# A change to a kernel

A Trainium2 kernel in Tile for eight cores. Each change is traced through the code before it is run; then its result is given, and at the end why.

## The inputs

From the reference program:

~~~python
D_MODEL = 1024
BATCH = 1
SEQ = 1024
DEPTH = 1
CHUNK = 64
D_MIX = D_MODEL
RWKV_HEADS = 8
RWKV_HEAD_DIM = 64
RWKV_WIDTH = RWKV_HEADS * RWKV_HEAD_DIM
DECAY_RANK = 64
A_RANK = 64
GATE_RANK = 128
GN_EPS = 64e-5
ATTN_HEADS = 8
ATTN_HEAD_DIM = 64
ATTN_WIDTH = ATTN_HEADS * ATTN_HEAD_DIM
IDX_HEADS = 8
IDX_DIM = 64
MAX_TOPK = 256
Q_BLOCK = 64
REL_BUCKETS = 32
REL_MAX_DISTANCE = 128
D_FF = 4 * D_MODEL
PLE_DIM = 256
NORM_EPS = 1e-6
LN_EPS = 1e-6
NEG_INF = -1e30
RWKV_SPLITS = (RWKV_WIDTH, DECAY_RANK, RWKV_WIDTH, RWKV_WIDTH, A_RANK, GATE_RANK)
RWKV_COLS = sum(RWKV_SPLITS)
DSA_SPLITS = (ATTN_WIDTH, ATTN_WIDTH, ATTN_WIDTH, IDX_HEADS * IDX_DIM, IDX_DIM, IDX_HEADS)
DSA_COLS = sum(DSA_SPLITS)
IN_COLS = RWKV_COLS + DSA_COLS
kernel_name = 'hybrid_rwkv7_dsa_stream_block'
_drawn_inputs = setup_float32
def setup_float32(seed: int = 0) -> dict:
    key = jax.random.key(0)
    ks = iter(jax.random.split(key, 32))
    nrm = lambda shape, s: jax.random.normal(next(ks), shape, jnp.float32) * s
    gain = lambda shape: 1.0 + nrm(shape, 0.05)
    H, N = RWKV_HEADS, RWKV_HEAD_DIM
    return {
        'x': nrm((BATCH, SEQ, D_MODEL), 1.0),
        'p': nrm((DEPTH, BATCH, SEQ, PLE_DIM), 1.0),
        'w_in': nrm((DEPTH, D_MODEL, IN_COLS), D_MODEL ** -0.5),
        'shift_mu': jax.random.uniform(next(ks), (DEPTH, RWKV_COLS), jnp.float32),
        'rwkv_w0': nrm((DEPTH, RWKV_WIDTH), 1.0) - 1.0,
        'rwkv_w2': nrm((DEPTH, DECAY_RANK, RWKV_WIDTH), 0.5 * DECAY_RANK ** -0.5),
        'rwkv_a0': nrm((DEPTH, RWKV_WIDTH), 0.1),
        'rwkv_a2': nrm((DEPTH, A_RANK, RWKV_WIDTH), 0.5 * A_RANK ** -0.5),
        'rwkv_g2': nrm((DEPTH, GATE_RANK, RWKV_WIDTH), GATE_RANK ** -0.5),
        'rwkv_k_k': 0.85 + nrm((DEPTH, RWKV_WIDTH), 0.05),
        'rwkv_k_a': 1.0 + nrm((DEPTH, RWKV_WIDTH), 0.05),
        'rwkv_r_k': nrm((DEPTH, H, N), 0.1),
        'rwkv_ln_g': gain((DEPTH, RWKV_WIDTH)),
        'rwkv_ln_b': nrm((DEPTH, RWKV_WIDTH), 0.02),
        'idx_k_ln_g': gain((DEPTH, IDX_DIM)),
        'idx_k_ln_b': nrm((DEPTH, IDX_DIM), 0.02),
        'rel_bias': nrm((REL_BUCKETS, ATTN_HEADS), 0.5),
        'w_out': nrm((DEPTH, D_MIX, D_MODEL), D_MIX ** -0.5),
        'w_ffn1': nrm((DEPTH, D_MODEL, D_FF), D_MODEL ** -0.5),
        'w_ffn2': nrm((DEPTH, D_FF, D_MODEL), D_FF ** -0.5),
        'w_ple': nrm((DEPTH, PLE_DIM, D_MODEL), PLE_DIM ** -0.5),
        'w_ple_gate': nrm((DEPTH, D_MODEL, D_MODEL), D_MODEL ** -0.5),
        'norm_mix_pre': gain((DEPTH, D_MODEL)),
        'norm_mix_post': gain((DEPTH, D_MODEL)),
        'norm_ffn_pre': gain((DEPTH, D_MODEL)),
        'norm_ffn_post': gain((DEPTH, D_MODEL)),
        'norm_ple_pre': gain((DEPTH, D_MODEL)),
        'norm_ple_post': gain((DEPTH, D_MODEL)),
    }
def setup_float32(seed=0):
    import zlib
    import numpy as np
    out = dict(_drawn_inputs(seed))
    spreads = {}
    factors = {'rwkv_k_k': 19.687,
     'rwkv_ln_b': 4.167,
     'idx_k_ln_g': 2.935,
     'idx_k_ln_b': 19.26,
     'norm_ple_pre': 5.697}
    for name, (base, spread) in spreads.items():
        noise = np.random.default_rng([zlib.crc32(name.encode()), seed]).standard_normal(out[name].shape)
        drawn = base * np.exp(spread * noise) if base else spread * noise
        out[name] = __import__('jax').numpy.asarray(drawn.astype(out[name].dtype))
    for name, factor in factors.items():
        out[name] = (out[name] * factor).astype(out[name].dtype)
    return out
def setup_inputs():
    return {k: jnp.asarray(v).astype(jnp.bfloat16) for k, v in setup_float32(0).items()}
~~~

## The kernel

This version passes the check below. Parts that the changes do not touch are left out, as marked.

~~~python
import math
from contextlib import ExitStack
import ml_dtypes
import numpy as np
import concourse.bass as bass
from concourse import mybir
F32 = mybir.dt.float32
BF = mybir.dt.bfloat16
ACT = mybir.ActivationFunctionType
ALU = mybir.AluOpType
AX = mybir.AxisListType
GROUPS = [list(range(8))]
NEG = -1e30
N_BISECT = 16
# ... lines 15 to 22 left out
    return np.where(rel > 0, 16, 0) + np.where(n < 8, n, large)
def _consts():
    i = np.arange(128)
    s, t = i[:, None], i[None, :]
    ident = (s == t).astype(np.float32)
    mask_a = np.concatenate([s < t, s <= t, s < t, s <= t], 1).astype(np.float32)
    mask_l = (t < s).astype(np.float32)
    blk = np.stack([i < 64, i >= 64], 1).astype(np.float32)
    flip = (s + t == 127).astype(np.float32)
    cb = np.concatenate([ident, mask_a, mask_l, blk, flip], 1)
    u = np.arange(384) - 255
    oh = (np.arange(32)[:, None] == _bucket(u)[None, :]).astype(np.float32)
    oh[15] -= 1.0
    q, k = np.arange(1024)[:, None], np.arange(1024)[None, :]
    causal = np.where(k < (q // 64 + 1) * 64, 0.0, NEG)
    return [a.astype(ml_dtypes.bfloat16) for a in (cb, oh, causal)]
_OFF = {
    "wB1": 0, "wC1": 17408, "kv_all": 0, "wout": 33792, "wf1_0": 50176, "wf1_1": 66560, "wf1_2": 82944,
# ... lines 41 to 68 stand in the diff
    V, A, P, T, SP = nc.vector, nc.scalar, nc.gpsimd, nc.tensor, nc.sync
    es = ExitStack()
    x_in = ins["x"]
    out = outs[0]
    def mm(o, l, r, start=True, stop=True, **kw):
        return T.matmul(o, lhsT=l, rhs=r, start=start, stop=stop, **kw)
    pid_sp = SP.partition_id()
    pid_p = P.partition_id()
    pool = es.enter_context(tc.sbuf_pool(name="sb", bufs=1))
    class _Tiles:
        def tile(self, shape, dt, name, tag=None, bufs=1):
            kw = dict(tag=tag) if tag else {}
            return pool.tile(list(shape), dt, name=name, bufs=bufs, offset=_OFF[tag or name], **kw)
    keep = win = mid = tail = wout_p = wf1_p = _Tiles()
    ps = es.enter_context(tc.psum_pool(name="ps", bufs=1))
    def big(name):
        return ps.tile([128, 2, 512], F32, tag="big", bufs=2, name=name)
    def small(name, shape=(128, 512), dt=F32, tag="s"):
        return ps.tile(list(shape), dt, tag=tag, bufs=2 if tag == "s" else 1, name=name)
# ... lines 88 to 103 left out
    xb = keep.tile([128, 1024], BF, name="xb")
    xh = mid.tile([1, 1024], BF, name="xh")
    SP.dma_start(out=xb[:], in_=x_in[0, bass.ds(pid_sp * 128, 128), :])
    SP.dma_start(out=xh[:], in_=x_in[0, bass.ds((pid_sp * 128 + 1023) % 1024, 1), :])
    cb = keep.tile([128, cb_np.shape[1]], BF, name="cb")
    A.dma_start(out=cb[:], in_=nc.inline_tensor(cb_np, name="cb_c")[:, :])
    prn_ = mid.tile([8, 128], BF, name="prn_")
    A.dma_start(out=prn_[:], in_=ins["norm_mix_pre"][0].rearrange("(a b) -> a b", b=128))
    iln = mid.tile([128, 2, 64], BF, name="iln")
    A.dma_start(out=iln[:, 0, :], in_=ins["idx_k_ln_g"][0].partition_broadcast(128))
    A.dma_start(out=iln[:, 1, :], in_=ins["idx_k_ln_b"][0].partition_broadcast(128))
    ident = cb[:, 0:128]
    mask_a = cb[:, 128:640]
    mask_l = cb[:, 640:768]
    blk = cb[:, 768:770]
    flip = cb[:, 770:898]
# ... lines 120 to 127 left out
    prme = mid.tile([30, 128], BF, name="prme")
# ... lines 129 to 131 left out
    prm = mid.tile([20, 128], BF, name="prm")
# ... lines 133 to 135 left out
    tab = mid.tile([32, 8], BF, name="tab")
# ... lines 137 to 145 left out
    mhalf = keep.tile([128, 16], F32, name="mhalf")
    V.memset(mhalf[:], -0.5)
    warm = mid.tile([128, 1], F32, name="warm")
    A.activation(out=warm[:], in_=mhalf[:, 0:1], func=ACT.Exp)
    onesq = keep.tile([128, 128], BF, name="onesq")
    V.memset(onesq[:], 1.0)
    one11 = mid.tile([1, 1], BF, name="one11")
    V.memset(one11[:], 1.0)
    flag8 = mid.tile([1, 8], F32, name="flag8")
    V.memset(flag8[:], 1.0)
    V.memset(flag8[:, 0:1], 0.0)
    pw = mid.tile([128, N_BISECT + 2], F32, name="pw")
    for i in range(N_BISECT + 2):
        V.memset(pw[:, i:i + 1], 2.0 ** -i)
    qiZ = mid.tile([128, 8, 128], BF, name="qiZ")
    V.memset(qiZ[:], 0.0)
    rm = mid.tile([128, 4, 128], BF, name="rm")
    V.memset(rm[:], 1.0)
    V.memset(rm[:, :, 0:1], 0.0)
    madd = mid.tile([128, 1152], BF, name="madd")
    V.memset(madd[:, 0:128], 0.0)
    flag = mid.tile([1, 1], F32, name="flag")
    P.tensor_copy(out=flag[:], in_=flag8[:, bass.ds(pid_p, 1)])
    Hs = mid.tile([64, 8, 64], F32, name="Hs")
    V.memset(Hs[:, 0, :], 0.0)
    def heat(n, tag="s"):
        o = small("heat", tag=tag)
        for _ in range(n):
            mm(o[:], ident, mask_a)
    junk = mid.tile([128, 1024], BF, name="junk")
    def rstd(ss, n, width, eps, parts=128):
        v = keep.tile([128, 8], F32, tag="rsv", bufs=3, name="rsv")
        V.tensor_scalar(out=v[0:parts, 0:width], in0=ss, scalar1=1.0 / n, scalar2=eps, op0=ALU.mult, op1=ALU.add)
        r = keep.tile([128, 8], F32, tag="rsr", bufs=3, name="rsr")
        P.tensor_tensor(out=r[0:parts, 0:width], in0=v[0:parts, 0:width], in1=mhalf[0:parts, 0:width], op=ALU.pow)
        return r
    pn1 = mid.tile([128, 8], F32, name="pn1")
    pp1 = small("pp1", (128, 8), BF)
    T.transpose(pp1[:], prn_[:], ident[0:8, 0:8])
    V.tensor_copy(out=pn1[:], in_=pp1[:])
    sel = mid.tile([128, 128], F32, name="sel")
    V.tensor_copy(out=sel[:], in_=ident)
    ssx = mid.tile([128, 1], F32, name="ssx")
    A.activation(out=junk[:], in_=xb[:], func=ACT.Square, accum_out=ssx[:])
    ptv = small("ptv", (8, 384), tag="s")
    mm(ptv[:], tab[:], oh[:])
    tv = mid.tile([8, 384], BF, name="tv")
    A.copy(out=tv[:], in_=ptv[:])
    scr = es.enter_context(tc.tile_pool(name="scr", bufs=1, space=bass.MemoryType.DRAM)).tile([8, 384], BF, name="scr_t")
    SP.dma_start(out=scr[:], in_=tv[:])
    heat(9)
    ssh = mid.tile([1, 1], F32, name="ssh")
    junk1 = mid.tile([1, 1024], BF, name="junk1")
    V.tensor_tensor_reduce(out=junk1[:], in0=xh[:], in1=xh[:], scale=1.0, scalar=0.0, op0=ALU.mult, op1=ALU.add, accum_out=ssh[:])
    rsh = rstd(ssh[:], 1024, 1, 1e-6, parts=1)
    rs1 = rstd(ssx[:], 1024, 1, 1e-6)
    hb = mid.tile([128, 1024], BF, name="hb")
    V.tensor_scalar(out=hb[:], in0=xb[:], scalar1=rs1[:, 0:1], scalar2=None, op0=ALU.mult)
    hh = mid.tile([1, 1024], BF, name="hh")
    V.tensor_scalar(out=hh[:], in0=xh[:], scalar1=rsh[0:1, 0:1], scalar2=flag[:, 0:1], op0=ALU.mult, op1=ALU.mult)
    hT = mid.tile([128, 8, 129], BF, name="hT")
    pt = small("pt", (128, 8, 128), BF)
    for kt in range(8):
        T.transpose(pt[:, kt, :], hb[:, kt * 128:(kt + 1) * 128], ident)
    V.tensor_tensor(out=hT[:, 0:5, 1:129], in0=pt[:, 0:5, :], in1=pn1[:, 0:5].unsqueeze(2).to_broadcast([128, 5, 128]), op=ALU.mult)
    for kt in range(5, 8):
        A.activation(out=hT[:, kt, 1:129], in_=pt[:, kt, :], func=ACT.Copy, scale=pn1[:, kt:kt + 1])
    ph = small("ph", (128, 8))
    for kt in range(8):
        mm(ph[:, kt:kt + 1], hh[:, kt * 128:(kt + 1) * 128], one11[:])
    V.tensor_tensor(out=hT[:, :, 0], in0=ph[:], in1=pn1[:], op=ALU.mult)
    pq = small("pq", (128, 4, 128), tag="o")
    pki = small("pki", (128, 72), tag="o2")
    for kt in range(8):
        mm(pki[:], hT[:, kt, 1:129], wA[:, kt, 512:584], start=kt == 0, stop=kt == 7)
    st6 = mid.tile([128, 6], F32, name="st6")
    V.bn_stats(out=st6[:], in_=pki[:, 0:64])
    mv = mid.tile([128, 2], F32, name="mv")
    V.bn_aggr(out=mv[:], in_=st6[:])
    rki = rstd(mv[:, 1:2], 1.0, 1, 1e-6)
    for j in range(2):
        for kt in range(8):
            mm(pq[:, j, :], wA[:, kt, j * 128:(j + 1) * 128], hT[:, kt, 1:129], start=kt == 0, stop=kt == 7)
    prmT = keep.tile([128, 30], F32, name="prmT")
    ppe = small("ppe", (128, 30), BF)
    T.transpose(ppe[:], prme[:], ident[0:30, 0:30])
    V.tensor_copy(out=prmT[:], in_=ppe[:])
    omu = mid.tile([128, 14], F32, name="omu")
    V.tensor_scalar(out=omu[:], in0=prmT[:, 0:14], scalar1=-1.0, scalar2=1.0, op0=ALU.mult, op1=ALU.add)
    hpar = mid.tile([128, 16], F32, name="hpar")
# ... lines 236 to 242 stand in the diff
    A.activation(out=sg[:], in_=pki[:, 64:72], func=ACT.Sign)
    kn = mid.tile([128, 64], F32, name="kn")
    V.tensor_scalar(out=kn[:], in0=pki[:, 0:64], scalar1=mv[:, 0:1], scalar2=rki[:, 0:1], op0=ALU.subtract, op1=ALU.mult)
    V.tensor_tensor(out=kn[:], in0=kn[:], in1=iln[:, 0, :], op=ALU.mult)
    kn2 = mid.tile([128, 2, 64], BF, name="kn2")
    V.tensor_tensor(out=kn2[:], in0=kn[:].unsqueeze(1).to_broadcast([128, 2, 64]), in1=iln[:, 1:2, :].to_broadcast([128, 2, 64]), op=ALU.add)
    pkT = small("pkT", (128, 128), BF)
    T.transpose(pkT[:], kn2[:].rearrange("p a b -> p (a b)"), ident)
    kiT = mid.tile([128, 128], BF, name="kiT")
    kiT_copy = V.tensor_copy(out=kiT[:], in_=pkT[:])
    dg = mid.tile([128, 8, 128], BF, name="dg")
    for h in range(8):
        V.tensor_scalar(out=dg[:, h, :], in0=ident, scalar1=sg[:, h:h + 1], scalar2=None, op0=ALU.mult)
    for j in range(2, 4):
        for kt in range(8):
            mm(pq[:, j, :], wA[:, kt, j * 128:(j + 1) * 128], hT[:, kt, 1:129], start=kt == 0, stop=kt == 7)
    for i in range(2):
        A.activation(out=qiZ[64 * i:64 * i + 64, :, :].rearrange("p (j i) t -> p j i t", i=2)[:, :, i, :], in_=pq[64 * i:64 * i + 64, :, :], func=ACT.Copy, scale=0.125)
    ki_all = mid.tile([128, 8, 128], BF, name="ki_all")
    with tc.collective(replica_groups=GROUPS, shared_outs=[ki_all[:]], sems=1) as cc:
        (sm,) = cc.sems
        inc = cc.remote_dma_broadcast_einops(ki_all[:], kiT[:], remote_sem=sm, repeat="R p f -> S p R f")
        cc.wait_inc(sm, inc, acquire=[ki_all[:]])
# ... lines 266 to 271 left out
    w2a2 = mid.tile([128, 512], BF, name="w2a2")
    g2 = mid.tile([128, 512], BF, name="g2")
    SP.dma_start(out=w2a2[0:64, :], in_=ins["rwkv_w2"][0])
    SP.dma_start(out=w2a2[64:128, :], in_=ins["rwkv_a2"][0])
    cmask = mid.tile([128, 1024], BF, name="cmask")
    SP.dma_start(out=cmask[:], in_=nc.inline_tensor(cm_np, name="cm_c")[bass.ds(pid_sp * 128, 128), :])
    wdma(wC1[:, :, 512:1024], w_in[:, :, 2304:2816])
    SP.dma_start(out=g2[:], in_=ins["rwkv_g2"][0])
    wdma(wC2[:], w_in[:, :, 2816:3328])
    wdma(wC1[:, :, 0:512], w_in[:, :, 1792:2304])
    prow(prm, 16, 4, ins["rwkv_r_k"][0].rearrange("h n -> (h n)"))
    prow(prm, 0, 8, ins["norm_ffn_pre"][0])
    prow(prm, 8, 8, ins["norm_ple_pre"][0])
    lng = mid.tile([128, 2, 512], BF, name="lng")
    P.dma_start(out=lng[:, 0, :], in_=ins["rwkv_ln_g"][0].partition_broadcast(128))
    P.dma_start(out=lng[:, 1, :], in_=ins["rwkv_ln_b"][0].partition_broadcast(128))
    zs = mid.tile([128, 6, 128], BF, name="zs")
# ... lines 289 to 294 left out
    def z_group(idxs, pz):
        for n, m in enumerate(idxs):
            for (w, c, wd, po) in cols[m]:
                for kt in range(8):
                    mm(pz[po:po + wd, n * 129:n * 129 + 129], w[:, kt, c:c + wd], hT[:, kt, :], start=kt == 0, stop=kt == 7)
        for n, m in enumerate(idxs):
            mi = mus[m]
            zt = mid.tile([128, 128], F32, tag="zt", bufs=4, name="zt")
            A.activation(out=zt[:], in_=pz[:, n * 129 + 1:n * 129 + 129], func=ACT.Copy, scale=omu[:, mi:mi + 1])
            V.scalar_tensor_tensor(out=zrk[:, m, :] if m < 8 else zs[:, mi - 8, :], in0=pz[:, n * 129:n * 129 + 128],
                                   scalar=prmT[:, mi:mi + 1], in1=zt[:], op0=ALU.mult, op1=ALU.add)
    S = big("S")
    rls = {}
    def score_qk(h):
        rl = mid.tile([128, 2, 512], BF, tag="rl", bufs=3, name="rl")
        if h % 2 == 0:
            pr = big("pr")
            for half in range(2):
                mm(pr[:, half, :], qiZ[:, h, :], ki_all[:, 4 * half:4 * half + 4, :])
            A.activation(out=rl[:], in_=pr[:], func=ACT.Relu, scale=aw[:, h:h + 1])
        else:
            for half in range(2):
                pr = small("pr", tag=("o", "o2")[half])
                mm(pr[:], qiZ[:, h, :], ki_all[:, 4 * half:4 * half + 4, :])
                if half:
                    A.activation(out=rl[:, half, :], in_=pr[:], func=ACT.Relu, scale=aw[:, h:h + 1])
                else:
                    V.tensor_scalar(out=rl[:, half, :], in0=pr[:], scalar1=0.0, scalar2=aw[:, h:h + 1], op0=ALU.max, op1=ALU.mult)
        rls[h] = rl
    def score_acc(h):
        for half in range(2):
            mm(S[:, half, :], dg[:, h, :], rls[h][:, half, :], start=h == 0, stop=h == 7)
    rT = zrk[:, 0:4, :]
    kT0 = zrk[:, 4:8, :]
    kk = mid.tile([128, 4, 128], F32, name="kk")
    sq = mid.tile([128, 4, 128], BF, name="sq")
    ssk = mid.tile([128, 8], F32, name="ssk")
    rn = mid.tile([128, 8], F32, name="rn")
    rnb = mid.tile([128, 8, 64], BF, name="rnb")
    tz = mid.tile([128, 128], BF, name="tz")
    sgz = mid.tile([128, 128], BF, name="sgz")
    lw = mid.tile([128, 4, 128], F32, name="lw")
    cum = mid.tile([128, 4, 128], F32, name="cum")
    mc = mid.tile([128, 2, 4], F32, name="mc")
    ta = mid.tile([128, 4, 128], F32, name="ta")
    sa = mid.tile([128, 4, 128], F32, name="sa")
    k2 = mid.tile([128, 4, 128], F32, name="k2")
    e2 = mid.tile([128, 4, 128], F32, name="e2")
    e3 = mid.tile([128, 4, 128], F32, name="e3")
    d1 = mid.tile([128, 4], F32, name="d1")
    emid = mid.tile([128, 4], F32, name="emid")
    dw = mid.tile([64, 4, 2], F32, name="dw")
    qT = mid.tile([128, 4, 128], BF, name="qT")
    kv = mid.tile([128, 1024], BF, name="kv")
    prmL = keep.tile([128, 20], F32, name="prmL")
    def k_own(js):
        for j in js:
            for kt in range(8):
                mm(pk2[:, j, :], wC1[:, kt, 512 + j * 128:512 + (j + 1) * 128], hT[:, kt, 1:129], start=kt == 0, stop=kt == 7)
    def v_own(kts):
        for kt in kts:
            mm(pv2[:], hT[:, kt, 1:129], wC2[:, kt, :], start=kt == 0, stop=kt == 7)
    z_group([4, 5, 6], small("pz"))
# ... lines 358 to 378 stand in the diff
    for j in range(4):
        A.activation(out=lw[:, j, :], in_=pu[:, j, :], func=ACT.Tanh, scale=0.5, bias=hpar[:, j:j + 1])
# ... lines 381 to 387 stand in the diff
    V.tensor_copy(out=mc[:, 0, :], in_=cum[:, :, 63])
    V.tensor_copy(out=mc[:, 1, :], in_=cum[:, :, 127])
    for j in range(4):
        A.activation(out=ta[:, j, :], in_=pa[:, j, :], func=ACT.Tanh, scale=0.5, bias=hpar[:, 4 + j:5 + j])
    prn = small("prn", (128, 4, 128))
# ... lines 393 to 402 stand in the diff
    e1 = lw
# ... lines 404 to 409 stand in the diff
    V.tensor_scalar(out=sa[:], in0=ta[:], scalar1=-0.5, scalar2=-0.5, op0=ALU.mult, op1=ALU.add)
    V.tensor_tensor(out=sa[:], in0=sa[:], in1=kk[:], op=ALU.mult)
    A.activation(out=d1[:], in_=d1[:], func=ACT.Exp)
    A.activation(out=emid[:], in_=mc[:, 0, :], func=ACT.Exp)
    z_group([12, 13], small("pz"))
    kr = mid.tile([128, 4, 2, 128], BF, name="kr")
# ... lines 416 to 427 stand in the diff
    bhat = mid.tile([128, 4, 128], BF, name="bhat")
    khat = mid.tile([128, 4, 128], BF, name="khat")
    d1b = d1[:].unsqueeze(2).to_broadcast([128, 4, 128])
    kru = mid.tile([128, 4, 2, 128], BF, name="kru")
    emb = emid[:].unsqueeze(2).to_broadcast([128, 4, 128])
    P.tensor_tensor(out=kru[:, :, 0, :], in0=kr[:, :, 0, :], in1=emb, op=ALU.mult)
# ... lines 434 to 450 stand in the diff
        bj = mid.tile([128, 1024], BF, tag="bj", bufs=1, name="bj")
        V.scalar_tensor_tensor(out=bj[:], in0=sc[:], scalar=dl[:, 0:1], in1=base[:].to_broadcast([128, 1024]),
                               op0=ALU.subtract, op1=ALU.is_ge, accum_out=cnt[:])
        nbase = mid.tile([128, 1], F32, tag="base", bufs=2, name="nbase")
        V.scalar_tensor_tensor(out=nbase[:], in0=base[:], scalar=dl[:, 0:1], in1=steps[:, i + 1:i + 2], op0=ALU.add, op1=ALU.subtract)
        nd = mid.tile([128, 1], F32, tag="dl", bufs=3, name="nd")
        V.tensor_scalar(out=nd[:], in0=cnt[:], scalar1=255.5, scalar2=steps[:, i:i + 1], op0=ALU.is_ge, op1=ALU.mult)
        probe.update(dl=nd, base=nbase)
    count = iter(range(1, N_BISECT + 1))
    def next_bisect():
        i = next(count, None)
        if i is not None:
            bisect_step(i)
        return i
    vtok = mid.tile([128, 512], BF, name="vtok")
    khtok = mid.tile([128, 512], BF, name="khtok")
    nbtok = mid.tile([128, 512], BF, name="nbtok")
    Q = []
# ... lines 469 to 471 left out
    for j in range(4):
        T.transpose(ptr[:, j, :], zs[:, j, :], ident)
    A.copy(out=vtok[:], in_=ptr[:, 0:4, :].rearrange("p a b -> p (a b)"))
    AM = []
    def a_matrix(h):
        j, o = h // 2, 64 * (h % 2)
        pA = small("pA", (128, 4, 128), tag=("o", "o2")[h % 2])
        rhs = kr[o:o + 64, j, :, :].rearrange("p a b -> p (a b)")
        mm(pA[:, 0:2, :].rearrange("p a b -> p (a b)"), bbar[o:o + 64, j, :], rhs)
        mm(pA[:, 2:4, :].rearrange("p a b -> p (a b)"), kbar[o:o + 64, j, :], rhs)
# ... lines 482 to 484 left out
        if h % 2:
            A.copy(out=amf, in_=pAf)
# ... lines 487 to 490 left out
    def l_matrix(j):
        pL = big("pL")
        for i in range(2):
            o = 64 * i
            mm(pL[:, i, 0:128], kr[o:o + 64, j, 0, :], bbar[o:o + 64, j, :])
        V.tensor_tensor(out=Q[j][:, :, 128:256], in0=pL[:, :, 0:128], in1=mask_l.unsqueeze(1).to_broadcast([128, 2, 128]), op=ALU.mult)
    def pk(j):
        p_ = big("pk")
        for i in range(2):
            mm(p_[:, 0, i * 64:i * 64 + 64], AM[2 * j + i][:, 2, :], vtok[:, (2 * j + i) * 64:(2 * j + i) * 64 + 64])
        A.copy(out=Q[j][:, :, 64:128], in_=p_[:, 0, 0:128].rearrange("p (i c) -> p i c", i=2))
    def key_tok():
        P.tensor_tensor(out=khat[:], in0=kbar[:], in1=d1b, op=ALU.mult)
        P.tensor_tensor(out=kru[:, :, 1, :], in0=kr[:, :, 1, :], in1=emb, op=ALU.mult)
    def tok(src, dst):
# ... lines 506 to 508 left out
        A.copy(out=dst, in_=pt_[:].rearrange("p a b -> p (a b)"))
# ... lines 510 to 515 left out
    pk(0)
    Sf = S[:].rearrange("p a b -> p (a b)")
    sc = mid.tile([128, 1024], F32, name="sc")
    smax = mid.tile([128, 1], F32, name="smax")
    smin = mid.tile([128, 1], F32, name="smin")
    V.tensor_reduce(out=smin[:], in_=Sf, axis=AX.X, op=ALU.min)
    a_matrix(4)
    a_matrix(5)
    l_matrix(2)
    pk(1)
    V.tensor_tensor_reduce(out=sc[:], in0=Sf, in1=cmask[:], scale=1.0, scalar=-3e38, op0=ALU.add, op1=ALU.max, accum_out=smax[:])
    a_matrix(6)
    a_matrix(7)
    l_matrix(3)
    key_tok()
    ptr3 = small("ptr3", (128, 4, 128), BF)
    for j in range(4):
        T.transpose(ptr3[:, j, :], kru[:, j, 0, :], ident)
    pk(2)
# ... lines 535 to 543 stand in the diff
    lo0 = mid.tile([128, 1], F32, name="lo0")
    V.scalar_tensor_tensor(out=lo0[:], in0=rng[:], scalar=-(2.0 ** -12), in1=smin[:], op0=ALU.mult, op1=ALU.add)
    rng2 = mid.tile([128, 1], F32, name="rng2")
    V.tensor_scalar(out=rng2[:], in0=rng[:], scalar1=1.0 + 2.0 ** -10, scalar2=1e-30, op0=ALU.mult, op1=ALU.add)
    steps = mid.tile([128, N_BISECT + 2], F32, name="steps")
    V.tensor_scalar(out=steps[:], in0=pw[:], scalar1=rng2[:, 0:1], scalar2=None, op0=ALU.mult)
    dl = mid.tile([128, 1], F32, tag="dl", bufs=3, name="dl")
    V.memset(dl[:], 0.0)
    base = mid.tile([128, 1], F32, tag="base", bufs=2, name="base")
    V.tensor_tensor(out=base[:], in0=lo0[:], in1=steps[:, 1:2], op=ALU.add)
    probe = dict(dl=dl, base=base)
    wb = mid.tile([128, 8, 256], BF, name="wb")
    for q in range(2):
        pw_ = big("pw_")
        for n in range(2):
            mm(pw_[:, n, :], flip, wflip[:, 4 * q + 2 * n:4 * q + 2 * n + 2, :].rearrange("p a b -> p (a b)"))
        A.copy(out=wb[:, 4 * q:4 * q + 4, :].rearrange("p a b -> p (a b)"), in_=pw_[:].rearrange("p a b -> p (a b)"))
    P.tensor_scalar(out=sgz[:], in0=sgz[:], scalar1=0.5, scalar2=0.5, op0=ALU.mult, op1=ALU.add)
    rkp = mid.tile([128, 4, 128], BF, name="rkp")
    P.tensor_tensor(out=rkp[:], in0=rT, in1=k2[:], op=ALU.mult)
    rkc = mid.tile([128, 4, 2], BF, name="rkc")
    P.tensor_tensor(out=rkc[:], in0=blk.unsqueeze(1).to_broadcast([128, 4, 2]), in1=prmL[:, 16:20].unsqueeze(2).to_broadcast([128, 4, 2]), op=ALU.mult)
    dgw = mid.tile([64, 8, 64], F32, name="dgw")
    P.tensor_tensor(out=dgw[:], in0=sel[0:64, 0:64].unsqueeze(1).to_broadcast([64, 8, 64]),
                    in1=dw[:].rearrange("p j i -> p (j i)").unsqueeze(2).to_broadcast([64, 8, 64]), op=ALU.mult)
    kv_all = mid.tile([128, 8, 1024], BF, name="kv_all")
    with tc.collective(replica_groups=GROUPS, shared_outs=[kv_all[:]], sems=1) as cc:
        (sm,) = cc.sems
        inc = cc.remote_dma_broadcast_einops(kv_all[:], kv[:], remote_sem=sm, repeat="R p f -> S p R f")
# ... lines 573 to 582 left out
    gt_ = mid.tile([128, 512], F32, name="gtok")
    bon = mid.tile([128, 8], F32, name="bon")
    LG = mid.tile([128, 512], F32, name="LG")
    CC = mid.tile([128, 512], F32, name="CC")
    def bonus():
        pg = small("pg")
        mm(pg[:], sgz[:], g2[:])
        A.copy(out=gt_[:], in_=pg[:])
        pb = small("pb", (128, 8))
        for j in range(4):
            mm(pb[:, 2 * j:2 * j + 2], rkp[:, j, :], rkc[:, j, :])
        A.copy(out=bon[:], in_=pb[:])
        P.tensor_tensor(out=CC[:].rearrange("p (h c) -> p h c", h=8), in0=vtok[:].rearrange("p (h c) -> p h c", h=8),
                        in1=bon[:].unsqueeze(2).to_broadcast([128, 8, 64]), op=ALU.mult)
        P.tensor_tensor(out=CC[:], in0=CC[:], in1=lng[:, 1, :], op=ALU.add)
        P.tensor_tensor(out=CC[:], in0=CC[:], in1=gt_[:], op=ALU.mult)
        P.tensor_tensor(out=LG[:], in0=lng[:, 0, :], in1=gt_[:], op=ALU.mult)
# ... lines 600 to 648 left out
    R2T = mid.tile([64, 8, 128], BF, name="R2T")
    rec = mid.tile([64, 8, 128], F32, name="rec")
    Hr = mid.tile([64, 8, 64], F32, name="Hr")
    Hb = mid.tile([64, 8, 64], BF, name="Hb")
    mix = mid.tile([128, 1024], BF, name="mix")
    osq = mid.tile([128, 8, 64], F32, name="osq")
# ... lines 655 to 661 left out
        A.copy(out=pay[:, 4 * hg:4 * hg + 4, :], in_=pMG[hg][:])
# ... lines 663 to 674 left out
        A.copy(out=R2T[:, 4 * hg:4 * hg + 4, :], in_=pR[:])
# ... lines 676 to 682 left out
    A.copy(out=Hs[:, 1, :], in_=rec[:, 0, 64:128])
# ... lines 684 to 690 left out
        A.copy(out=Hs[:, r + 1, :], in_=pH[:, r - 1, :])
# ... lines 692 to 694 left out
    base, dl = probe["base"], probe["dl"]
    thr = mid.tile([128, 1], F32, name="thr")
    V.scalar_tensor_tensor(out=thr[:], in0=base[:], scalar=dl[:, 0:1], in1=steps[:, N_BISECT + 1:N_BISECT + 2], op0=ALU.add, op1=ALU.subtract)
    hi = mid.tile([128, 1], F32, name="hi")
    lo = mid.tile([128, 1], F32, name="lo")
    V.scalar_tensor_tensor(out=hi[:], in0=steps[:, N_BISECT:N_BISECT + 1], scalar=1.0 + 2.0 ** -5, in1=thr[:], op0=ALU.mult, op1=ALU.add)
    V.scalar_tensor_tensor(out=lo[:], in0=steps[:, N_BISECT:N_BISECT + 1], scalar=-(2.0 ** -5), in1=thr[:], op0=ALU.mult, op1=ALU.add)
    gt = mid.tile([128, 1024], BF, name="gt")
    chi = mid.tile([128, 1], F32, name="chi")
    V.tensor_scalar(out=gt[:], in0=sc[:], scalar1=hi[:, 0:1], scalar2=None, op0=ALU.is_ge, op1=ALU.add, accum_out=chi[:])
    eq = mid.tile([128, 1024], BF, name="eq")
    V.tensor_scalar(out=eq[:], in0=sc[:], scalar1=lo[:, 0:1], scalar2=None, op0=ALU.is_ge)
    need = mid.tile([128, 1], F32, name="need")
    V.tensor_scalar(out=need[:], in0=chi[:], scalar1=-1.0, scalar2=256.0, op0=ALU.mult, op1=ALU.add)
    pre = mid.tile([128, 1024], F32, name="pre")
    V.tensor_tensor_scan(out=pre[:], data0=eq[:], data1=gt[:], initial=0.0, op0=ALU.add, op1=ALU.subtract)
    V.scalar_tensor_tensor(out=eq[:], in0=pre[:], scalar=need[:, 0:1], in1=eq[:], op0=ALU.is_le, op1=ALU.mult)
    V.tensor_tensor(out=eq[:], in0=eq[:], in1=gt[:], op=ALU.max)
    V.tensor_scalar(out=madd[:, 128:1152], in0=eq[:], scalar1=1.0, scalar2=-NEG, op0=ALU.subtract, op1=ALU.mult)
# ... lines 714 to 722 left out
    with tc.collective(replica_groups=GROUPS, shared_outs=[Hr[:]], sems=1) as cc:
        (sm,) = cc.sems
        inc = cc.remote_dma_broadcast_einops(Hr[:], Hs[:], remote_sem=sm, rearrange="R p S f -> S p R f")
        cc.wait_inc(sm, inc, acquire=[Hr[:]])
# ... lines 727 to 732 left out
    def group_norm(pO):
        s1 = mid.tile([128, 8], F32, name="s1")
        V.tensor_reduce(out=s1[:], in_=pO[:], axis=AX.X, op=ALU.add)
        s2 = mid.tile([128, 8], F32, name="s2")
        V.tensor_reduce(out=s2[:], in_=osq[:], axis=AX.X, op=ALU.add)
        mean = mid.tile([128, 8], F32, name="mean")
        V.tensor_scalar(out=mean[:], in0=s1[:], scalar1=1.0 / 64, scalar2=None, op0=ALU.mult)
        msq = mid.tile([128, 8], F32, name="msq")
        V.tensor_tensor(out=msq[:], in0=mean[:], in1=mean[:], op=ALU.mult)
        var = mid.tile([128, 8], F32, name="var")
        V.scalar_tensor_tensor(out=var[:], in0=s2[:], scalar=1.0 / 64, in1=msq[:], op0=ALU.mult, op1=ALU.subtract)
        V.tensor_scalar(out=var[:], in0=var[:], scalar1=0.0, scalar2=None, op0=ALU.max)
        gr = rstd(var[:], 1.0, 8, 64e-5)
        yt = mid.tile([128, 8, 64], F32, name="yt")
        V.tensor_tensor(out=yt[:], in0=pO[:], in1=mean[:].unsqueeze(2).to_broadcast([128, 8, 64]), op=ALU.subtract)
        return gr, yt
    def group_out(gr, yt):
        ytf = yt[:].rearrange("p a b -> p (a b)")
        P.tensor_tensor(out=yt[:], in0=yt[:], in1=gr[:, 0:8].unsqueeze(2).to_broadcast([128, 8, 64]), op=ALU.mult)
        P.tensor_tensor(out=ytf, in0=ytf, in1=LG[:], op=ALU.mult)
        P.tensor_tensor(out=mix[:, 0:512], in0=ytf, in1=CC[:], op=ALU.add)
    postg = keep.tile([128, 3, 1024], BF, name="postg")
    pown = keep.tile([128, 256], BF, name="pown")
    for n, nm_ in enumerate(["norm_mix_post", "norm_ffn_post", "norm_ple_post"]):
        SP.dma_start(out=postg[:, n, :], in_=ins[nm_][0].partition_broadcast(128))
    SP.dma_start(out=pown[:], in_=ins["p"][0, 0])
    wple = tail.tile([128, 2, 1024], BF, name="wple")
    wdma(wple[:], ins["w_ple"][0].rearrange("(k p) c -> p k c", p=128))
    pD = small("pD", (128, 8, 64), tag="o2")
    den = mid.tile([128, 8], F32, name="den")
    def att_soft(h):
        nl = mid.tile([128, 1024], F32, tag="nl", bufs=2, name="nl")
        nm = mid.tile([128, 1], F32, tag="nm", bufs=2, name="nm")
        V.tensor_tensor_reduce(out=nl[:], in0=pls[h][:].rearrange("p a b -> p (a b)"), in1=bias[h % 3][:, 128:1152], scale=-1.0, scalar=3e38,
                               op0=ALU.add, op1=ALU.min, accum_out=nm[:])
        pe = mid.tile([128, 1024], BF, tag="pe", bufs=3, name="pe")
        A.activation(out=pe[:], in_=nl[:], func=ACT.Exp, scale=-1.0, bias=nm[:, 0:1], accum_out=den[:, h:h + 1])
# ... lines 770 to 773 left out
            T.transpose(ppt[:, kt, :], pe[:, kt * 128:(kt + 1) * 128], ident)
        return ppt
    def att_pt(h, ppt):
        pT = mid.tile([128, 8, 128], BF, tag="pT", bufs=2, name="pT")
        (A.copy if h in (1, 3, 4) else V.tensor_copy)(out=pT[:], in_=ppt[:])
        return pT
    def att_pv(h, pT):
        for kt in range(8):
            mm(pD[:, h, :], pT[:, kt, :], kv_all[:, kt, 512 + h * 64:512 + h * 64 + 64], start=kt == 0, stop=kt == 7)
    att_bias(1)
    P.tensor_copy(out=bias[2][:], in_=madd[:])
    att_bias(2)
    pes, pts = {}, {}
    pes[0] = att_soft(0)
    pes[1] = att_soft(1)
    for h in range(8):
        if h + 2 < 8:
            att_qk(h + 2)
# ... lines 792 to 798 stand in the diff
        if h + 3 < 8:
# ... lines 800 to 811 stand in the diff
    heat(4, "o")
    rden = mid.tile([128, 8], F32, name="rden")
    V.reciprocal(out=rden[:], in_=den[:])
    for c in range(2):
        V.tensor_tensor(out=mix[:, 512 + 256 * c:768 + 256 * c].rearrange("p (h c) -> p h c", h=4), in0=pD[:, 4 * c:4 * c + 4, :],
                        in1=rden[:, 4 * c:4 * c + 4].unsqueeze(2).to_broadcast([128, 4, 64]), op=ALU.mult)
    wf2 = []
    f2v = ins["w_ffn2"][0].rearrange("(k p) c -> p k c", p=128)
    for c in range(4):
        w = tail.tile([128, 8, 1024], BF, name=f"wf2_{c}")
        wdma(w[:], f2v[:, c * 8:(c + 1) * 8, :])
        wf2.append(w)
    wgate = tail.tile([128, 8, 1024], BF, name="wgate")
    wdma(wgate[:], ins["w_ple_gate"][0].rearrange("(k p) c -> p k c", p=128))
    def half_(n):
        return slice(512 * n, 512 * n + 512)
    def transposed(src, gcol, name):
        d = keep.tile([128, 8, 128], BF, tag="tT", bufs=2, name=name)
        for n in range(2):
# ... lines 831 to 833 left out
            if gcol is None:
                (V.tensor_copy if n else A.copy)(out=d[:, 4 * n:4 * n + 4, :], in_=pt_[:])
            else:
                V.tensor_tensor(out=d[:, 4 * n:4 * n + 4, :], in0=pt_[:],
                                in1=prmL[:, gcol + 4 * n:gcol + 4 * n + 4].unsqueeze(2).to_broadcast([128, 4, 128]), op=ALU.mult)
        return d
    def sumsq(parts, scale=1.0):
        ss2 = tail.tile([128, 2], F32, tag="ss2", bufs=2, name="ss2")
        for n, ap in enumerate(parts):
            jk = tail.tile([128, 512], BF, tag="jk", bufs=2, name="jk")
            A.activation(out=jk[:], in_=ap, func=ACT.Square, scale=scale, accum_out=ss2[:, n:n + 1])
        ss = tail.tile([128, 1], F32, tag="ss", bufs=2, name="ss")
        V.tensor_tensor(out=ss[:], in0=ss2[:, 0:1], in1=ss2[:, 1:2], op=ALU.add)
        return ss
    def post(pso, xin, gi, xout):
        ss = sumsq([pso[:, 0, :], pso[:, 1, :]])
        r = rstd(ss[:], 1024, 1, 1e-6)
        tmp = tail.tile([128, 1024], BF, tag="tmp", bufs=1, name="tmp")
        for n in range(2):
            V.scalar_tensor_tensor(out=tmp[:, half_(n)], in0=pso[:, n, :], scalar=r[:, 0:1], in1=postg[:, gi, half_(n)], op0=ALU.mult, op1=ALU.mult)
            V.tensor_tensor(out=xout[:, half_(n)], in0=tmp[:, half_(n)], in1=xin[:, half_(n)], op=ALU.add)
    mixT = transposed(mix[:], None, "mixT")
# ... lines 856 to 859 left out
    x2 = tail.tile([128, 1024], BF, name="x2")
    post(pm_, xb, 0, x2)
    pTp = small("pTp", (128, 2, 128), BF, tag="o")
    for kt in range(2):
        T.transpose(pTp[:, kt, :], pown[:, kt * 128:(kt + 1) * 128], ident)
    pT_ = tail.tile([128, 2, 128], BF, name="pT_")
    A.copy(out=pT_[:], in_=pTp[:])
    ple = tail.tile([128, 1024], BF, name="ple")
    for half in range(2):
        pp_ = small("pple", tag="o")
        for kt in range(2):
            mm(pp_[:], pT_[:, kt, :], wple[:, kt, half_(half)], start=kt == 0, stop=kt == 1)
        A.copy(out=ple[:, half_(half)], in_=pp_[:])
# ... lines 873 to 875 left out
    ss = sumsq([x2[:, half_(0)], x2[:, half_(1)]])
    r2 = rstd(ss[:], 1024, 1, 1e-6)
    dr2 = tail.tile([128, 128], BF, name="dr2")
    V.tensor_scalar(out=dr2[:], in0=ident, scalar1=r2[:, 0:1], scalar2=None, op0=ALU.mult)
    pr2 = small("pr2", (128, 128), tag="o2")
    mm(pr2[:], onesq[:], dr2[:])
    r2b = tail.tile([128, 128], F32, name="r2b")
    A.copy(out=r2b[:], in_=pr2[:])
    fT = []
    for g in range(8):
# ... lines 886 to 890 left out
        r1 = tail.tile([128, 4, 128], BF, tag="r1", bufs=2, name="r1")
        V.scalar_tensor_tensor(out=r1[:], in0=p1[:], scalar=0.0, in1=r2b[:].unsqueeze(1).to_broadcast([128, 4, 128]), op0=ALU.max, op1=ALU.mult)
        f = tail.tile([128, 4, 128], BF, name=f"fT{g}")
        A.activation(out=f[:], in_=r1[:], func=ACT.Square)
# ... lines 895 to 901 left out
    x3 = tail.tile([128, 1024], BF, name="x3")
# ... lines 903 to 906 left out
    ss = sumsq([x3[:, half_(0)], x3[:, half_(1)]])
    r3 = rstd(ss[:], 1024, 1, 1e-6)
    r3h = tail.tile([128, 1], F32, name="r3h")
    V.tensor_scalar(out=r3h[:], in0=r3[:, 0:1], scalar1=0.5, scalar2=None, op0=ALU.mult)
# ... lines 911 to 914 left out
    th = tail.tile([128, 1024], BF, name="th")
    gp = tail.tile([128, 1024], F32, name="gp")
    for n in range(2):
        A.activation(out=th[:, half_(n)], in_=pgt[:, n, :], func=ACT.Tanh, scale=r3h[:, 0:1])
        V.scalar_tensor_tensor(out=gp[:, half_(n)], in0=th[:, half_(n)], scalar=1.0, in1=ple[:, half_(n)], op0=ALU.add, op1=ALU.mult)
    ss = sumsq([gp[:, half_(0)], gp[:, half_(1)]], scale=0.5)
    r4 = rstd(ss[:], 1024, 1, 1e-6)
    r4h = tail.tile([128, 1], F32, name="r4h")
    V.tensor_scalar(out=r4h[:], in0=r4[:, 0:1], scalar1=0.5, scalar2=None, op0=ALU.mult)
    fin = tail.tile([128, 1024], BF, name="fin")
    tmp = tail.tile([128, 1024], BF, tag="tmp", bufs=1, name="tmp")
    for n in range(2):
        V.scalar_tensor_tensor(out=tmp[:, half_(n)], in0=gp[:, half_(n)], scalar=r4h[:, 0:1], in1=postg[:, 2, half_(n)], op0=ALU.mult, op1=ALU.mult)
        V.tensor_tensor(out=fin[:, half_(n)], in0=tmp[:, half_(n)], in1=x3[:, half_(n)], op=ALU.add)
    every = tail.tile([128, 8, 1024], BF, name="every")
    with tc.collective(replica_groups=GROUPS, shared_outs=[every[:]], sems=1) as cc:
        (sm,) = cc.sems
        inc = cc.remote_dma_broadcast_einops(every[:], fin[:], remote_sem=sm, repeat="R p f -> S p R f")
# ... lines 933 to 935 left out
~~~

## The check

Each version is built for the chip and then run in the instruction-level simulator with its race detector on. The run must end, and the outputs must be finite and agree with the reference within bounds. A version can fail by a data race, a semaphore race, a deadlock, NaN or inf, wrong values, a read of memory that it has not written, or a refusal by the build. The simulator fills memory that was never written with NaN and refuses most reads of bytes that still belong to an earlier tile. Tile gives a tile its slot at its first write; tiles of one tag take their slots in the order in which the code first writes them, while other ready work may be reordered; a deadlock over slots is found when the kernel is built.

## Change 1, to the kernel above

~~~diff
--- before.py
+++ after.py
@@ -41,28 +41,28 @@
     "wf1_3": 99328, "wf2_0": 16384, "wf2_1": 115712, "wf2_2": 132096, "wf2_3": 148480, "wgate": 164864, "every": 0,
     "wB2": 115712, "wA": 17408, "wC2": 126976, "nl": 16384, "rl": 135168, "postg": 181248, "pe": 148480,
     "wflip": 141312, "zrk": 145408, "sc": 115712, "wb": 119808, "pay": 24576, "rec": 28672, "pre": 123904,
-    "wple": 187392, "pT": 191488, "tT": 195584, "gp": 16384, "q0": 154624, "q1": 135168, "q2": 138240, "q3": 157696,
-    "madd": 160768, "bias0": 128000, "bias1": 130304, "bias2": 132608, "hT": 149504, "xb": 199680, "xh": 26752,
-    "qiZ": 151584, "Hs": 163072, "junk": 28800, "junk1": 30848, "hb": 32896, "hh": 34944, "dg": 157696,
-    "ki_all": 153632, "cmask": 165120, "lng": 167168, "kk": 169216, "lw": 0, "cum": 2048, "ta": 4096, "sa": 6144,
-    "k2": 171264, "e2": 8192, "e3": 10240, "kv": 169216, "zt": 173312, "kr": 12288, "kru": 175360, "dgw": 128000,
-    "bj": 165120, "gtok": 130048, "LG": 141312, "CC": 143360, "R2T": 145408, "Hr": 24576, "mix": 201728, "osq": 26624,
-    "gt": 173312, "eq": 177408, "yt": 24576, "x2": 0, "jk": 203776, "tmp": 191488, "ple": 32768, "r1": 2048,
-    "x3": 20480, "th": 22528, "fin": 24576, "cb": 205824, "zs": 14336, "rm": 155680, "w2a2": 159744, "g2": 179456,
-    "sq": 171264, "rnb": 6144, "qT": 147456, "bbar": 2048, "bhat": 16384, "khat": 151584, "kbar": 3072,
-    "vtok": 195584, "khtok": 16384, "nbtok": 180480, "am0": 196608, "am1": 197632, "am2": 198656, "am3": 201728,
-    "am4": 202752, "am5": 203776, "am6": 204800, "am7": 207648, "rkp": 132096, "Hb": 28672, "fT0": 4096, "fT1": 5120,
+    "wple": 187392, "pT": 191488, "tT": 195584, "gp": 16384, "q0": 128000, "q1": 131072, "q2": 154624, "q3": 134144,
+    "madd": 157696, "bias0": 137216, "bias1": 139520, "bias2": 141824, "hT": 149504, "xb": 199680, "xh": 26752,
+    "qiZ": 151584, "Hs": 160000, "junk": 28800, "junk1": 30848, "hb": 32896, "hh": 34944, "dg": 162048,
+    "ki_all": 153632, "cmask": 164096, "lng": 166144, "kk": 168192, "lw": 0, "cum": 2048, "ta": 4096, "sa": 6144,
+    "k2": 170240, "e2": 8192, "e3": 10240, "kv": 172288, "zt": 174336, "kr": 176384, "kru": 178432, "dgw": 137216,
+    "bj": 162048, "gtok": 139264, "LG": 144128, "CC": 146176, "R2T": 164096, "Hr": 24576, "mix": 201728, "osq": 26624,
+    "gt": 168192, "eq": 174336, "yt": 24576, "x2": 0, "jk": 203776, "tmp": 191488, "ple": 32768, "r1": 2048,
+    "x3": 20480, "th": 22528, "fin": 24576, "cb": 205824, "zs": 12288, "rm": 155680, "w2a2": 170240, "g2": 180480,
+    "sq": 171264, "rnb": 6144, "qT": 166144, "bbar": 16384, "bhat": 181504, "khat": 151584, "kbar": 123904,
+    "vtok": 195584, "khtok": 16384, "nbtok": 182528, "am0": 196608, "am1": 197632, "am2": 198656, "am3": 201728,
+    "am4": 202752, "am5": 203776, "am6": 204800, "am7": 207648, "rkp": 152608, "Hb": 28672, "fT0": 4096, "fT1": 5120,
     "fT2": 6144, "fT3": 7168, "fT4": 8192, "fT5": 9216, "fT6": 10240, "fT7": 11264, "oh": 36992, "tv": 37760,
-    "sel": 181504, "pown": 208672, "pT_": 2048, "r2b": 12288, "prn_": 38528, "iln": 38784, "prme": 39040,
-    "prm": 156704, "onesq": 209184, "kn": 26752, "kn2": 27008, "kiT": 33792, "tz": 7168, "sgz": 182016, "dr2": 5120,
-    "prmT": 156960, "pw": 182272, "rsv": 209440, "rsr": 209536, "prmL": 209632, "steps": 209728, "dl": 134912,
-    "mhalf": 209824, "omu": 157088, "hpar": 157152, "base": 135008, "cnt": 135072, "nm": 29696, "ss2": 207648,
-    "ss": 193536, "tab": 39296, "warm": 30848, "one11": 39328, "flag8": 39360, "flag": 39392, "pn1": 39424,
-    "ssx": 39456, "ssh": 39488, "st6": 28800, "mv": 28832, "aw": 157216, "sg": 34048, "ssk": 157248, "rn": 157280,
-    "mc": 15872, "d1": 15904, "emid": 15936, "dw": 182368, "smax": 152608, "smin": 152640, "rng": 152672,
-    "lo0": 152704, "rng2": 152736, "rkc": 133120, "bon": 133152, "thr": 26624, "hi": 26656, "lo": 26688, "chi": 26720,
-    "need": 26752, "den": 32768, "s1": 29760, "s2": 29792, "mean": 29824, "msq": 29856, "var": 29888, "rden": 32800,
-    "r3h": 26624, "r4h": 26656,
+    "sel": 183552, "pown": 208672, "pT_": 2048, "r2b": 12288, "prn_": 38528, "iln": 38784, "prme": 39040,
+    "prm": 156704, "onesq": 209184, "kn": 26752, "kn2": 27008, "kiT": 33792, "tz": 7168, "sgz": 184064, "dr2": 5120,
+    "prmT": 209440, "pw": 209568, "rsv": 209664, "rsr": 209760, "prmL": 209856, "steps": 209952, "dl": 210048,
+    "mhalf": 210144, "omu": 210208, "hpar": 210272, "base": 210336, "cnt": 210400, "nm": 210464, "ss2": 210528,
+    "ss": 210592, "tab": 210656, "warm": 210688, "one11": 210720, "flag8": 210752, "flag": 210784, "pn1": 210816,
+    "ssx": 210848, "ssh": 210880, "st6": 210912, "mv": 210944, "aw": 210976, "sg": 211008, "ssk": 211040,
+    "rn": 211072, "mc": 211104, "d1": 211136, "emid": 211168, "dw": 211200, "smax": 211232, "smin": 211264,
+    "rng": 211296, "lo0": 211328, "rng2": 211360, "rkc": 211392, "bon": 211424, "thr": 211456, "hi": 211488,
+    "lo": 211520, "chi": 211552, "need": 211584, "den": 211616, "s1": 211648, "s2": 211680, "mean": 211712,
+    "msq": 211744, "var": 211776, "rden": 211808, "r3h": 211840, "r4h": 211872,
 }
 def kernel(tc, ins, outs):
     nc = tc.nc
@@ -236,7 +236,7 @@
     V.tensor_scalar(out=hpar[:, 0:4], in0=prmT[:, 14:18], scalar1=0.5, scalar2=None, op0=ALU.mult)
     V.tensor_scalar(out=hpar[:, 4:12], in0=prmT[:, 22:30], scalar1=0.5, scalar2=None, op0=ALU.mult)
     V.tensor_scalar(out=hpar[:, 12:16], in0=prmT[:, 26:30], scalar1=-0.5, scalar2=1.0, op0=ALU.mult, op1=ALU.add)
-    heat(5)
+    heat(2)
     aw = mid.tile([128, 8], F32, name="aw")
     sg = mid.tile([128, 8], F32, name="sg")
     A.activation(out=aw[:], in_=pki[:, 64:72], func=ACT.Abs, scale=8 ** -0.5)
@@ -358,21 +358,19 @@
     z_group([7, 0, 1], small("pz"))
     V.tensor_tensor(out=kk[:], in0=kT0, in1=prmT[:, 18:22].unsqueeze(2).to_broadcast([128, 4, 128]), op=ALU.mult)
     z_group([2, 3], small("pz"))
+    A.activation(out=sq[:], in_=kk[:], func=ACT.Square)
     score_qk(0)
-    A.activation(out=sq[:], in_=kk[:], func=ACT.Square)
     score_qk(1)
+    z_group([8, 9], small("pz"))
     pss = small("pss", (128, 8))
     for j in range(4):
         mm(pss[:, 2 * j:2 * j + 2], sq[:, j, :], blk)
     V.tensor_scalar(out=ssk[:], in0=pss[:], scalar1=1e-24, scalar2=None, op0=ALU.max)
     P.tensor_tensor(out=rn[:], in0=ssk[:], in1=mhalf[:, 0:8], op=ALU.pow)
-    z_group([8, 9], small("pz"))
     A.activation(out=tz[0:64, :], in_=zs[0:64, 4, :], func=ACT.Tanh)
     V.tensor_copy(out=tz[64:128, :], in_=zs[64:128, 4, :])
     A.activation(out=sgz[:], in_=zs[:, 5, :], func=ACT.Tanh, scale=0.5)
-    V.tensor_copy(out=rnb[:], in_=rn[:].unsqueeze(2).to_broadcast([128, 8, 64]))
     score_acc(0)
-    score_qk(2)
     pu = small("pu", (128, 4, 128))
     for j in range(4):
         mm(pu[:, j, :], w2a2[0:64, j * 128:(j + 1) * 128], tz[0:64, :])
@@ -381,7 +379,9 @@
     pa = small("pa", (128, 4, 128))
     for j in range(4):
         mm(pa[:, j, :], w2a2[64:128, j * 128:(j + 1) * 128], tz[64:128, :])
+    score_qk(2)
     score_acc(1)
+    V.tensor_copy(out=rnb[:], in_=rn[:].unsqueeze(2).to_broadcast([128, 8, 64]))
     V.tensor_scalar(out=lw[:], in0=lw[:], scalar1=-0.5 * C_DECAY, scalar2=-0.5 * C_DECAY, op0=ALU.mult, op1=ALU.add)
     V.tensor_tensor_scan(out=cum[:].rearrange("p a b -> p (a b)"), data0=rm[:].rearrange("p a b -> p (a b)"),
                          data1=lw[:].rearrange("p a b -> p (a b)"), initial=0.0, op0=ALU.mult, op1=ALU.add)
@@ -393,10 +393,12 @@
     for j in range(4):
         mm(prn[:, j, :], rnb[:, 2 * j:2 * j + 2, :].rearrange("p a b -> p (a b)"), ident)
     V.tensor_tensor(out=cum[:], in0=cum[:], in1=mc[:, 0, :].unsqueeze(2).to_broadcast([128, 4, 128]), op=ALU.subtract)
+    V.tensor_tensor(out=kk[:], in0=prn[:], in1=kk[:], op=ALU.mult)
     score_qk(3)
     score_acc(2)
+    pk2 = small("pk2", (128, 4, 128))
+    k_own((0, 1))
     z_group([10, 11], small("pz"))
-    V.tensor_tensor(out=kk[:], in0=prn[:], in1=kk[:], op=ALU.mult)
     A.activation(out=e3[:], in_=cum[:], func=ACT.Exp, scale=-1.0)
     A.activation(out=e2[:], in_=cum[:], func=ACT.Exp)
     V.tensor_tensor(out=lw[:], in0=cum[:], in1=lw[:], op=ALU.subtract)
@@ -404,6 +406,7 @@
     V.tensor_tensor(out=d1[:], in0=mc[:, 1, :], in1=mc[:, 0, :], op=ALU.subtract)
     score_qk(4)
     score_acc(3)
+    k_own((2, 3))
     A.activation(out=e1[:], in_=lw[:], func=ACT.Exp)
     P.tensor_tensor(out=k2[:], in0=ta[:], in1=hpar[:, 8:12].unsqueeze(2).to_broadcast([128, 4, 128]), op=ALU.mult)
     P.tensor_tensor(out=k2[:], in0=k2[:], in1=hpar[:, 12:16].unsqueeze(2).to_broadcast([128, 4, 128]), op=ALU.add)
@@ -416,12 +419,16 @@
     P.tensor_tensor(out=kr[:, :, 1, :], in0=rT, in1=e2[:], op=ALU.mult)
     score_qk(5)
     score_acc(4)
+    A.copy(out=kv[:, 0:512], in_=pk2[:].rearrange("p a b -> p (a b)"))
+    pv2 = small("pv2", (128, 512))
+    v_own(range(0, 4))
     bbar = mid.tile([128, 4, 128], BF, name="bbar")
     V.tensor_tensor(out=bbar[:], in0=sa[:], in1=e3[:], op=ALU.mult)
     V.tensor_tensor(out=kr[:, :, 0, :], in0=kk[:], in1=e1[:], op=ALU.mult)
     pm = small("pm", (64, 2, 4))
     for i in range(2):
         mm(pm[:, i, :], sel[:, 64 * i:64 * i + 64], mc[:, 1, :])
+    A.activation(out=dw[:].rearrange("p j i -> p i j"), in_=pm[:], func=ACT.Exp)
     pp = small("pp", (128, 20), BF)
     T.transpose(pp[:], prm[:], ident[0:20, 0:20])
     V.tensor_copy(out=prmL[:], in_=pp[:])
@@ -434,17 +441,14 @@
     P.tensor_tensor(out=bhat[:], in0=bbar[:], in1=d1b, op=ALU.mult)
     score_qk(6)
     score_acc(5)
+    v_own(range(4, 8))
     V.tensor_tensor(out=k2[:], in0=k2[:], in1=kT0, op=ALU.mult)
     kbar = mid.tile([128, 4, 128], BF, name="kbar")
     V.tensor_tensor(out=kbar[:], in0=k2[:], in1=e3[:], op=ALU.mult)
     score_qk(7)
     score_acc(6)
-    pk2 = small("pk2", (128, 4, 128))
-    k_own((0, 1))
     score_acc(7)
-    k_own((2, 3))
-    A.copy(out=kv[:, 0:512], in_=pk2[:].rearrange("p a b -> p (a b)"))
-    A.activation(out=dw[:].rearrange("p j i -> p i j"), in_=pm[:], func=ACT.Exp)
+    A.copy(out=kv[:, 512:1024], in_=pv2[:])
     def bisect_step(i):
         dl, base = probe["dl"], probe["base"]
         cnt = mid.tile([128, 1], F32, tag="cnt", bufs=2, name="cnt")
@@ -535,9 +539,6 @@
     for j in range(4):
         A.copy(out=Q[j][:, :, 0:64], in_=ptr3[:, j, :].rearrange("p (i c) -> p i c", i=2))
     pk(3)
-    pv2 = small("pv2", (128, 512))
-    v_own(range(8))
-    A.copy(out=kv[:, 512:1024], in_=pv2[:])
     tok(bhat, nbtok[:])
     rng = mid.tile([128, 1], F32, name="rng")
     V.tensor_tensor(out=rng[:], in0=smax[:], in1=smin[:], op=ALU.subtract)
@@ -792,7 +793,7 @@
         ppt = att_tr(h, pes[h])
         if h:
             att_pv(h - 1, pts[h - 1])
-        if h == 0:
+        if h == 1:
             A.copy(out=Hb[:], in_=Hr[:])
             for g in range(8):
                 mm(pO[:, g, :], R2T[:, g, :], Hb[:, g, :], start=False, stop=True, skip_group_check=True)
@@ -800,12 +801,12 @@
             att_bias(h + 3)
         if h + 2 < 8:
             pes[h + 2] = att_soft(h + 2)
-        if h == 0:
+        if h == 1:
             A.activation(out=osq[:], in_=pO[:], func=ACT.Square)
         pts[h] = att_pt(h, ppt)
-        if h == 1:
+        if h == 2:
             gn = group_norm(pO)
-        if h == 3:
+        if h == 4:
             group_out(*gn)
     heat(3, "o")
     att_pv(7, pts[7])
~~~

### Trace

1. Hunks in order.
   - `_OFF` moves many fixed SBUF offsets. Small tiles go to private slots from 209440 up.
   - `heat(5)` becomes `heat(2)` (PSUM tag "s").
   - The `sq` Square moves before `score_qk(0)`, and `z_group([8, 9])` before `pss`. `score_qk(2)` and the `rnb` copy move later.
   - The `kk` multiply by `prn` moves up. `pk2` and `k_own` move up among the score heads.
   - The `kv[:, 0:512]` copy, `pv2`, both halves of `v_own`, and `dw` move up.
   - The old `pv2` block after `pk(3)` is removed.
   - In the attention loop `Hb`/`pO` and `osq` go from h 0 to 1, `group_norm` from 1 to 2, `group_out` from 3 to 4.

2. Top of the map, in bytes. `onesq` 209184+256=209440. `prmT` 30×4 padded to 128 gives 209568. `pw` 18×4 padded to 96 gives 209664. `rsv` and `rsr`, 3×32 each, give 209856. `prmL` 96 gives 209952, `steps` 96 gives 210048, `dl` 96 gives 210144, `mhalf` 64 gives 210208, `omu` 64, `hpar` 64 gives 210336. `base`, `cnt`, `nm`, `ss2`, `ss` take 64 each and give 210656. Everything after is one 32-byte slot, the last being `r4h` at 211840, ending at 211904. The Trainium skill's SBUF page leaves about 208 KiB after the descriptor scratch, so about 900 bytes remain.

3. Fixed offsets mean that a tile's first write waits for the last access of every older tile on those bytes. If the older tile is read later in the code, and that read depends on the new write or on work behind it in an engine's order, the build meets a cycle. The new overlaps below are tested on that rule.

4. `wC2` is 8×512×2=8192 bytes, 126976–135168. New `q0` 128000–131072, `q1` –134144 and `q3` 134144–137216 lie on it (the spacing gives 3072 bytes each). Does `wC2` outlive the first Q write? `v_own` is its printed reader, and its last call is now `v_own(range(4, 8))` after `score_acc(5)`; `Q = []` comes later. With the old place after `pk(3)` this would have been a cycle, but the diff removes that block. `q3` also meets `rl` (135168–141312), last read by `score_acc(7)`, again before Q.

5. `q2` 154624–157696 covers the end of `ki_all` (–155680), `rm` (–156704) and `prm` (–156960). Their last reads are `score_qk(7)`, the cumulative scan and the `pp` transpose. All precede Q.

6. `wB1` runs 0–17408. Now `zs` is at 12288–13824 and `bbar` at 16384–17408. By widths (1088 and 704 columns) `wB1` appears to hold r, w, k, so its last reader would be the decay part of `z_group([8, 9])`; the `cols` table is left out. In `z_group` all matmuls of the call precede the `zs` write, and `zs` lay inside `wB1` before as well. `lw`, `tz`, `rnb` and `bbar` are all written after that group. `rnb` (6144–7168) and `tz` (7168–7424) share bytes with `sa`, whose write follows the `prn` and `pa` matmuls.

7. `bbar` and `khtok` both sit at 16384. Could `khtok` be written while `l_matrix(3)` still needs `bbar`? Its natural source is `khat`, first written in `key_tok()`, which is called after `a_matrix(7)` and `l_matrix(3)`. `bhat` read `bbar` earlier. The call filling `khtok` is left out, but on that source it cannot come too soon.

8. Row 162048–184320.
   - `dg`/`bj` share 162048–164096: `dg` ends at `score_acc(7)`, and `bj` starts with bisection.
   - `R2T` lies on `cmask` (164096–166144), read last when `sc` is made.
   - `w2a2` 170240–171264 and `sq` 171264–172288 together lie under `k2`: `pu`, `pa` and `pss` precede the first `k2` write.
   - `kv` 172288–174336 now has only later tail tiles above it, so its early copy waits on no older tile.
   - `zt` –176384, `kr` –178432, `kru` –180480, `g2` –181504, `bhat` –182528, `nbtok` –183552, `sel` –184064 and `sgz` –184320 abut. `gt` covers only `kk`, and `eq` only `zt`. `postg` loads much later.

9. `zrk` is 145408–149504. `LG` 144128–146176 and `CC` 146176–148224 now touch it. The last printed reads of `zrk` are `rkp` from `rT` and `k2` from `kT0`; `bonus()` is defined after both, so its writes to `CC` and `LG` follow. `wflip` (–145408) ends with the `wb` loop. `kbar` 123904–124928 is on `wB2`, finished at `z_group([12, 13])`; `pre` comes after bisection.

10. `qT` 166144–167168 lies on `lng` 166144–168192. `lng` is loaded early and read in `bonus()`. The `qT` write and the `bonus()` call are both in left-out lines, so their order is not visible. If `qT` came first, it would be a cycle over the slot. Nothing printed shows that order, so this remains an open risk.

11. PSUM tag "s" has two slots. `prn` is freed by the `kk` multiply, which now precedes `pk2`. From then `pk2` holds one slot and `pz` for [10, 11] and [12, 13] turn over in the other. The copy to `kv[:, 0:512]` frees `pk2`; `pv2` takes a slot. `pm` takes the other and is read at once by the `dw` Exp, then `pp` takes it and goes to `prmL`. `pv2` is copied before `ptr`. No third "s" tile is ever held. "big" has `S` plus one `pr`, unchanged.

12. Accumulation. Does a matmul between the halves of `v_own` disturb `pv2`? `start=kt == 0` and `stop=kt == 7` leave kt 0–3 open while `pm`, `pp` and `pr` run. The skill's PSUM page has `first_mm` clear only the bank written, and each tile has its own bank, so kt=4 adds to the kept sum. In `pk2` each j completes inside one `k_own` call. `(2, 3)` clears bits of finished columns, not data.

13. Values. `sq` reads `kk` before normalisation: Square precedes the `prn` multiply. `rnb` follows `rn` and precedes `prn`. `tz` and `sgz` read `zs` 4 and 5 after `z_group([8, 9])`. `rls[2]` is set by `score_qk(2)` before `score_acc(2)`. `kv` is complete before its collective. The moved `kv` copies are ScalarE reads of PSUM into bf16 SBUF, which is legal.

14. Attention loop. At h=0 none of the moved lines runs. At h=1 `Hb` is copied, `pO` finished, `osq` made. At h=2 `gn` is set, with `yt` on `Hr`'s 24576 after `Hb` has read `Hr`. At h=4 `group_out(*gn)` writes `mix[:, 0:512]`, before `mixT`. At h=7 none runs. `pO` stays live one trip longer; its tag is left out, and h=2 has the same tile pattern as h=1, with `ppt` copied out every trip. `heat(3, "o")` follows the loop.

15. Every overlap that can be read closes, and order and values hold. The riskiest access is the first `q0` write over `wC2`, closed by `v_own(range(4, 8))` standing ahead of `Q = []`. What remains is the unseen `qT` against `lng`, which would be a slot deadlock. The forecast is a pass.

Verdict before the run: it passes the check (chance of passing: 80 in 100).

### Result

The version passed the check.

## Why change 1 passed

A near version deadlocked:

~~~text
concourse.bass_interp.DeadlockException: Deadlock detected!
Tile pp_697 (needed by I-698, InstMatmult from kernel.py::432) is waiting for a slot of tag 's' of pool 'ps' (bufs=2); all of that tag's slots are held by pm_694, pv2_686.
If the tiles on a line above must be live at the same time, raise bufs= for their tag or give some of them another tag.
Core 0, ins I-699, InstTensorCopy from kernel.py::433 deadlocked waiting for instruction I-698, InstMatmult from kernel.py::432 to complete in instruction I-699
Core 0, ins I-707, InstMatmult from kernel.py::74 deadlocked waiting for instruction I-698, InstMatmult from kernel.py::432 to start in instruction I-707
[cut]
~~~

From that version to this one (the hunks that bear on the fault; one other is left out):

~~~diff
--- before.py
+++ after.py
@@ -429,4 +429,5 @@
     for i in range(2):
         mm(pm[:, i, :], sel[:, 64 * i:64 * i + 64], mc[:, 1, :])
+    A.activation(out=dw[:].rearrange("p j i -> p i j"), in_=pm[:], func=ACT.Exp)
     pp = small("pp", (128, 20), BF)
     T.transpose(pp[:], prm[:], ident[0:20, 0:20])
@@ -449,5 +450,4 @@
     score_acc(7)
     A.copy(out=kv[:, 512:1024], in_=pv2[:])
-    A.activation(out=dw[:].rearrange("p j i -> p i j"), in_=pm[:], func=ACT.Exp)
     def bisect_step(i):
         dl, base = probe["dl"], probe["base"]
~~~

The fragile place is tag "s", which has two slots. When `pp = small("pp", (128, 20), BF)` is first written, `pv2` already holds one slot: `v_own(range(0, 4))` has run, `v_own(range(4, 8))` comes later, and only `A.copy(out=kv[:, 512:1024], in_=pv2[:])` releases it. `pm` holds the other. What frees that slot in time is `A.activation(out=dw[:].rearrange("p j i -> p i j"), in_=pm[:], func=ACT.Exp)`, placed directly before `pp`: it is the only printed reader of `pm`.

In the near version this Exp stood after the `pv2` copy. The message names the pair: pp_697 waits for tag 's', held by pm_694 and pv2_686. The `pp` transpose sits on the Tensor queue before the second half of `v_own`; the `pv2` copy needs that half, and the Exp follows the copy on the Scalar queue. The message lists only the first links, so the rest of this cycle is likely, read from the code.

The rule comes from the message and the code: a tile needing a third live slot waits until a holder's last access, read or write, has finished. In the kernel before the change the Exp was equally late, but no `pv2` was open there, so `pp` found a slot.

On a chip. No chip run of this version is shown, and a pass in the simulator leaves that open.

The trace in hindsight. Step 11 decided it: `pm` "is read at once by the dw Exp, then pp takes it", with `pv2` in the other slot. That is the line the near version lacked.

Step 2 is false in one number: "the last being `r4h` at 211840". 211840 is `r3h`; `r4h` is at 211872, and 211872+32 gives the stated end 211904, so the margin of about 900 bytes stands.

Step 15 ranked `q0` over `wC2` as the riskiest access, though the two-slot order of step 11 was tighter.

Steps 6, 7, 10, 13 (the `zs` indices, through `mus`) and 14 rested partly on left-out lines. The pass settles for the build and the simulator the doubt of step 10, `qT` against `lng`: no slot cycle.

To carry over. When a half-finished PSUM accumulation is moved among other tiles of a two-slot tag, check that each tile sharing the tag has its last access before the next one is first written.
